# A change to a kernel

A Trainium2 kernel in raw Bass. Each change is traced through the code before it is run; then its result is given, and at the end why.

## The inputs

From the reference program:

~~~python
D_MODEL = 1024
BATCH = 1
SEQ = 256
DEPTH = 2
N_MIXERS = 2
D_FF = 4 * D_MODEL
NORM_EPS = 1e-6
GLA_HEADS = 4
GLA_DK = D_MODEL // 2 // GLA_HEADS
GLA_DV = D_MODEL // GLA_HEADS
GLA_GATE_RANK = 16
GLA_TAU = 16.0
GLA_CHUNK = 64
GLA_IN = 2 * GLA_HEADS * GLA_DK + 2 * D_MODEL + GLA_GATE_RANK
DIFF_HEADS = 8
DIFF_DH = D_MODEL // DIFF_HEADS // 2
DIFF_DV = 2 * DIFF_DH
DIFF_IN = 3 * D_MODEL
ROPE_THETA = 500000.0
ROPE_DIM = DIFF_DH // 4
Q_BLOCK = 128
N_GLA = (DEPTH + 1) // 2
N_DIFF = DEPTH // 2
EPS = 1e-6
BLOCK = 128
RET_HEADS = D_MODEL // 256
RET_DK = 256
RET_DV = 2 * RET_DK
RET_QK = RET_HEADS * RET_DK
RET_V = RET_HEADS * RET_DV
RET_IN = 2 * RET_QK + 2 * RET_V
ROPE_BASE = 10000.0
SB_HEADS = D_MODEL // 64
SB_DH = 64
SB_IN = 3 * SB_HEADS * SB_DH
D_FF_2 = 2816
CONV_W = 3
_drawn_inputs = setup_inputs
def setup_inputs(seed=0):
    out = dict(first_inputs(seed))
    for name, value in second_inputs(seed + 1).items():
        if name != "x":
            out[name + "_2"] = value
    return out
def setup_inputs(seed=0):
    import zlib
    import numpy as np
    out = dict(_drawn_inputs(seed))
    spreads = {}
    factors = {'gla_b_a': 3.28,
     'gla_b_r': 8.0,
     'gla_norm_g': 3.488,
     'diff_subln_g': 3.161,
     'sb_norm_2': 5.107,
     'ffn_norm_2': 3.095,
     'ffn_conv_b_2': 3.135,
     'final_norm_2': 2.82}
    for name, (base, spread) in spreads.items():
        noise = np.random.default_rng([zlib.crc32(name.encode()), seed]).standard_normal(out[name].shape)
        drawn = base * np.exp(spread * noise) if base else spread * noise
        out[name] = __import__('jax').numpy.asarray(drawn.astype(out[name].dtype))
    for name, factor in factors.items():
        out[name] = (out[name] * factor).astype(out[name].dtype)
    return out
~~~

## The kernel

This version passes the check below. Parts that the changes do not touch are left out, as marked.

~~~python
import math
import numpy as np
import concourse.bass as bass
from concourse import mybir
from contextlib import ExitStack
P = 128
T = 256
TT = T // P
D = 1024
KT = D // P
DEPTH = 2
F_MLP = 4 * D
EPS = 1e-6
GH_, GDK, GDV, GCH = 4, 128, 256, 64
GRANK, GTAU = 16, 16.0
DH_, DDH, DDV = 8, 64, 128
# ... lines 17 to 22 left out
NSLOT = 4
CHUNK = 2048
# ... lines 25 to 34 left out
C_DQ = C_M0 + 2 * UNITS
C_DK, C_DV, C_DO = C_DQ + 4, C_DQ + 8, C_DQ + 12
# ... lines 37 to 49 left out
ADA_RING = 4
# ... lines 51 to 57 left out
COL_CONV = COL_BA + GH_
NCOL = COL_CONV + 2 * 2 * FT * (CONV + 1)
S_ID = 0
# ... lines 61 to 73 left out
        self.sem, self.n = sem, 0
# ... lines 75 to 78 left out
def build(nc, x_d, pos_d, stream_d, ada_d, cols_d, shp_d, retc_d, wa_d, wa2_d, br_d, gng_d, lam_d, sub_d,
# ... lines 80 to 85 left out
    with ctx:
        def sb(name, shape, dt=f32):
            return ctx.enter_context(nc.sbuf_tensor(name, shape, dt))
        def sem(name):
            return ctx.enter_context(nc.semaphore(name))
        raw = sb("raw", [P, NSLOT, CHUNK])
        w_hi = sb("w_hi", [P, NSLOT, CHUNK], f32r)
        w_lo = sb("w_lo", [P, NSLOT, CHUNK], f32r)
        x = sb("x", [P, TT, D])
        h_hi = sb("h_hi", [P, KT, T], f32r)
        h_lo = sb("h_lo", [P, KT, T], f32r)
        row = sb("row", [P, D])
        acc = sb("acc", [P, D])
        ada_offset = nc.sbuf_base
        ada = sb("ada", [P, ADA_RING, D])
# ... lines 101 to 107 left out
        sub = sb("sub", [P, DDV])
# ... lines 109 to 113 left out
        el = sb("el", [P, GH_ * 4])
        stat = sb("stat", [P, 2, 16])
        arena_offset = nc.sbuf_base
        arena = sb("arena", [P, 12 * 1024])
        A0 = arena_offset
        def at(name, word, shape, dt=f32):
            return nc.alloc_sbuf_tensor_at(name, [P, *shape], dt, offset=A0 + 4 * word)
        xn = at("xn", 0, [TT, D])
        h32 = at("h32", 2048, [KT, T])
        nd = at("nd", 4096, [TT, P])
        sq_out = at("sq_out", 4352, [TT, D])
        g_eb = at("g_eb", 0, [GH_, T])
        g_en = at("g_en", 1024, [GH_, T])
        g_es = at("g_es", 2048, [GH_, T])
        g_q = at("g_q", 3072, [GH_, TT, 2, P])
        g_ki = at("g_ki", 5120, [GH_, T])
        g_ks = at("g_ks", 6144, [GH_, T])
        g_w2 = at("g_w2", 6144, [GH_ * GDK])
# ... lines 132 to 135 left out
        srow = at("srow", 7168, [D])
        g_v = at("g_v", 7168, [TT, D])
        g_r = at("g_r", 9216, [TT, D])
        g_z = at("g_z", 9216, [GH_, T])
        g_t = at("g_t", 10240, [GH_, T])
        g_b = at("g_b", 11264, [GH_, T])
        g_kst = at("g_kst", 11264, [GH_, TT, P])
        g_sm = at("g_sm", 0, [GH_, TT, P])
        g_st = at("g_st", 1024, [2, 3, GDV])
        g_o = at("g_o", 5120, [TT, D])
# ... lines 146 to 152 left out
        d_q = at("d_q", 0, [TT, D])
        d_k = at("d_k", 2048, [TT, D])
        d_v = at("d_v", 4096, [TT, D])
        d_qt = at("d_qt", 6144, [KT, T])
        d_kt = at("d_kt", 8192, [KT, T])
        d_rt = at("d_rt", 10240, [4, TT, 16, 8])
        d_p = at("d_p", 0, [3, 2, 3 * P])
# ... lines 160 to 165 stand in the diff
        ang = at("ang", 10752, [4, TT, 8])
        r_q = at("r_q", 0, [KT, T])
        r_k = at("r_k", 2048, [KT, T])
        r_v = at("r_v", 4096, [TT, RH_ * RDV])
        r_g = at("r_g", 8192, [TT, RH_ * RDV])
        y_hi = at("y_hi", 0, [KT, T], f32r)
        y_lo = at("y_lo", 2048, [KT, T], f32r)
        A1 = ada_offset
        def in_ada(name, word, shape):
            return nc.alloc_sbuf_tensor_at(name, [P, *shape], f32, offset=A1 + 4 * word)
# ... lines 176 to 181 left out
        s_v = at("s_v", 4096, [TT, D])
        s_b = at("s_b", 6144, [3, 2, 2, 3 * P])
        ps = ctx.enter_context(nc.psum_tensor("ps", [P, 8, 512], f32))
        ident = shp[:, S_ID:S_ID + P]
# ... lines 186 to 188 left out
        used = [sem(f"used{i}") for i in range(NSLOT)]
        ada_in = [sem(f"ada_in{i}") for i in range(ADA_RING)]
        early_in = [sem(f"early_in{i}") for i in range(2 * NSLOT)]
        ada_more = [sem(f"ada_more{i}") for i in range(ADA_RING)]
# ... lines 193 to 211 left out
        y_part = sem("y_part")
        tr_done = sem("tr_done")
        hh_done = sem("hh_done")
        hl_done = sem("hl_done")
        x_done = sem("x_done")
        y_act = sem("y_act")
# ... lines 218 to 247 left out
        o_done = sem("o_done")
# ... lines 249 to 259 left out
        dtr_act = sem("dtr_act")
        ds_mm = sem("ds_mm")
        ds_max = sem("ds_max")
        ds_exp = sem("ds_exp")
        da_done = sem("da_done")
        dat_mm = sem("dat_mm")
        dat_done = sem("dat_done")
        do_mm = sem("do_mm")
        do_act = sem("do_act")
        drs = sem("drs")
        rs_mm = sem("rs_mm")
        rsm_done = sem("rsm_done")
        ro_mm = sem("ro_mm")
        rsq = sem("rsq")
        rrs = sem("rrs")
        ry = sem("ry")
        z_ready = sem("z_ready")
        sln = sem("sln")
# ... lines 278 to 294 left out
        (TR_N0, TR_GO, TR_N1, TR_N2, TR_DO, TR_N3, TR_N4, TR_RA, TR_RB, TR_N5, TR_N6, TR_N7) = range(12)
        (Y_GV, Y_GR, Y_GOUT, Y_M0, Y_DQ, Y_DK, Y_DV, Y_DOUT, Y_M1, Y_RV0, Y_RV1, Y_RG0, Y_RG1, Y_ROUT, Y_F0,
         Y_SV, Y_SOUT, Y_F1) = range(18)
        BY_ACT = [Y_GV, Y_DQ, Y_DK, Y_DV, Y_RV0, Y_RV1, Y_RG0, Y_RG1, Y_SV]
# ... lines 299 to 301 left out
        Y_LAST = [C_GQ - 1, C_GO - 1, C_M0 - 1, C_DQ - 1, C_DK - 1, C_DV - 1, C_DO - 1, C_M1 - 1, C_RQ - 1,
                  C_RV + 3, C_RG - 1, C_RG + 3, C_RO - 1, C_F0 - 1, C_SQ - 1, C_SO - 1, C_F1 - 1, NCHUNK - 1]
        def y_read(y, bank):
            if y in BY_ACT:
                return y_act, 4 * BY_ACT.index(y) + bank + 1
            return y_dve, 4 * BY_DVE.index(y) + bank + 1
# ... lines 308 to 311 left out
        def early_slot(s):
            r = s - ADA_RING
            if 0 <= r < 2 * NSLOT:
                return raw[:, r // 2, (r % 2) * D:(r % 2 + 1) * D], early_in[r], 16
            return ada[:, s % ADA_RING, :], ada_in[s % ADA_RING], 16 if s < ADA_RING else 32
        def slot_visit(c):
            return c if isinstance(c, tuple) else (c % NSLOT, c // NSLOT)
        def multiplied(c):
            s, v = slot_visit(c)
            return used[s], v + 1
        def ffn_chunk(c0, g, part):
            if part == 2:
# ... lines 324 to 330 stand in the diff
            k = ap.shape[1]
            return ap.rearrange("p (o k) -> p o k", o=1).to_broadcast([P, n, k])
        @block.sync
        def _(sp):
            sp.dma_start(cols[:, :], cols_d).then_inc(cols_in, 16)
            for s in range(2 * KT):
                part, k = s % 2, s // 2
                if s >= ADA_RING + 2 * NSLOT:
                    if part:
                        sp.wait_ge(ada_pe, (s - 2 * NSLOT - ADA_RING) // 2 + 1)
                    else:
                        sp.wait_ge(ada_step, s - 2 * NSLOT - ADA_RING + 2)
# ... lines 343 to 349 left out
            for c in range(NSLOT):
                sp.wait_ge(ada_step, ADA_RING + 2 * c + 2)
                sp.wait_ge(ada_pe, ADA_RING // 2 + c + 1)
# ... lines 353 to 366 left out
        def _(pool):
# ... lines 368 to 382 left out
            def ada_load(s):
                pool.wait_ge(ada_step, s - ADA_RING + 1)
                pool.dma_start(ada[:, s % ADA_RING, :], ada_d[s * P:(s + 1) * P, :]).then_inc(ada_more[s % ADA_RING], 16)
# ... lines 386 to 388 left out
            for s in range(2 * KT, 2 * KT + ADA_RING):
                ada_load(s)
            pool.wait_ge(hl_done, 4)
            pool.memset(g_q[:, :, :, :, :], 0.0).then_inc(qzero, 1)
            for s in range(2 * KT + ADA_RING, 5 * KT):
                ada_load(s)
            pool.wait_ge(*y_read(Y_GR, 3))
            gate_bias(0)
            for h in range(GH_):
                pool.wait_ge(gsq_done, 2 * h + 2)
                inverse_rms(stat[:, 1, 2 * h:2 * h + 2], stat[:, 0, 2 * h:2 * h + 2], 2, GDV).then_inc(grs_done, 1)
            norm(1)
            with pool.Fori(0, MLP_BODIES) as i:
                for k in range(KT):
                    pool.wait_ge(ada_step, i * KT + (5 * KT + k - ADA_RING + 1))
                    pool.dma_start(ada[:, k % ADA_RING, :], ada_d[bass.ds((i * KT + (5 * KT + k)) * P, P), :])\
# ... lines 405 to 416 stand in the diff
            for s in range(11 * KT + ADA_RING, ADA_STEPS):
                ada_load(s)
            pool.wait_ge(ada_step, ADA_STEPS)
            pool.dma_start(retc[:, :], retc_d).then_inc(retc_in, 16)
            pool.wait_ge(ada_mm, ADA_PARTS)
            pool.dma_start(acc[:, :], fg_d).then_inc(fg_in, 16)
# ... lines 423 to 425 left out
            for h in range(RH_):
                pool.wait_ge(rsq, 2 * h + 2)
                inverse_rms(stat[:, 1, 2 * h:2 * h + 2], stat[:, 0, 2 * h:2 * h + 2], 2, RDV).then_inc(rrs, 1)
# ... lines 429 to 431 left out
        def _(act):
            ac = Count(act_chain)
            def hi(c):
                if not isinstance(c, tuple) and c >= NCHUNK:
                    return
                s, v = slot_visit(c)
                act.wait_ge(raw_in[s], v * 16 + 16)
                if isinstance(c, tuple) or v:
                    act.wait_ge(used[s], v)
                act.activation(w_hi[:, s, :], raw[:, s, :], ACT.Copy).then_inc(hi_done[s], 1)
            def squares(k, x_count, dst=sq_out):
                for n in range(4):
# ... lines 444 to 449 left out
                    act.activation(dst[:, t, part], x[:, t, part], ACT.Square, scale=D ** -0.5,
                                   accum_out=ssq[:, 2 * half + t:2 * half + t + 1]).then_inc(ssq_done, 1)
# ... lines 452 to 455 left out
            def norm_rows(stage, scale_col, bias_col):
                for b in range(4):
                    act.wait_ge(tr_done, 4 * stage + b + 1)
                    for j in range(2):
                        kt = 2 * b + j
                        last = act.activation(h32[:, kt, :], ps[:, 4 + b, j * T:(j + 1) * T], ACT.Identity,
                                              bias=bias_col(kt) if bias_col else 0.0, scale=scale_col(kt))
                    if b == 3:
                        ac.inc(last)
                        act.wait_ge(act_chain, ac.n)
                        last = act.activation(h_hi[:, 2 * b:2 * b + 2, :], h32[:, 2 * b:2 * b + 2, :], ACT.Copy)
                    last.then_inc(hh_done, 1)
            def split_stage(stage, dst):
                for b in range(4):
                    act.wait_ge(tr_done, 4 * stage + b + 1)
                    act.activation(dst[:, 2 * b:2 * b + 2, :].rearrange("p k t -> p (k t)"), ps[:, 4 + b, :],
                                   ACT.Copy).then_inc(hh_done, 1)
            def read_y(y, dst, scale=1.0, func=ACT.Copy):
                for b in range(4):
                    act.wait_ge(*y_written(y, b))
                    act.activation(dst[:, b // 2, (b % 2) * 512:(b % 2 + 1) * 512], ps[:, b, :], func, scale=scale)\
                        .then_inc(y_act, 1)
            def gate_row():
                act.wait_ge(gate_mm, 1)
                for j in range(2):
                    last = act.activation(row[:, j * 512:(j + 1) * 512], ps[:, 6 + j, :], ACT.Copy, scale=-1.0)
# ... lines 482 to 487 left out
            act.activation(g_wah[:, :], g_wa[:, :], ACT.Copy).then_inc(wah_done, 1)
# ... lines 489 to 494 left out
            act.activation(maskr[:, 0:P], ident, ACT.Copy)
            act.activation(maskr[:, P:4 * P], shp[:, S_CAUS:S_CAUS + 3 * P], ACT.Copy).then_inc(mask_done, 1)
            act.wait_ge(ada_pe, KT)
            for j in range(2):
                act.activation(srow[0:1, j * 512:(j + 1) * 512], ps[0:1, 2 + j, :], ACT.Copy).then_inc(srow_done, 1)
            hi(0)
            act.wait_ge(gsc_done, 1)
            norm_rows(TR_N0, lambda kt: gsc[:, kt:kt + 1], lambda kt: mod[:, SH_T * KT + kt:SH_T * KT + kt + 1])
# ... lines 503 to 517 left out
            read_y(Y_GV, g_v)
            for c in range(C_GV + 3, C_GR + 2):
                hi(c + 4)
            for b in range(2):
                act.wait_ge(kt_mm, b + 1)
                act.activation(g_kst[:, 2 * b:2 * b + 2, :, :].rearrange("p h t k -> p (h t k)"), ps[:, 6 + b, :],
                               ACT.Copy).then_inc(kst_done, 1)
            for c in range(C_GR + 2, C_GO):
                hi(c + 4)
            for b in range(4):
                act.wait_ge(*y_read(Y_GR, b))
                g = g_r[:, b // 2, (b % 2) * 512:(b % 2 + 1) * 512]
                act.activation(g, g, ACT.Silu).then_inc(silu_done, 1)
            for h in range(GH_):
                act.wait_ge(go_mm, h + 1)
                for t in range(TT):
                    k = 2 * h + t
                    act.activation(h_hi[:, k, :], ps[:, h, t * GDV:(t + 1) * GDV], ACT.Square,
                                   accum_out=stat[:, 0, k:k + 1]).then_inc(gsq_done, 1)
            split_stage(TR_GO, h_hi)
# ... lines 538 to 540 left out
            norm(1, X_GLA, TR_N1, C_GO + 7, lambda kt: gsc[:, KT + kt:KT + kt + 1],
                 lambda kt: mod[:, SH_C * KT + kt:SH_C * KT + kt + 1])
            def mlp(layer, c0):
                B = UNITS * layer
                def unit(u, par, later, c):
# ... lines 546 to 548 left out
                    act.activation(m_r[:, par, :], ps[:, 4 + par, :], ACT.Relu).then_inc(relu_done, 1)
                    act.wait_ge(relu_done, u + 1)
                    act.activation(hid_hi[:, par, :, :].rearrange("p f t -> p (f t)"), m_r[:, par, :], ACT.Square)\
# ... lines 552 to 573 left out
            norm(2, X_M0, TR_N2, C_DQ + 3, lambda kt: gsc[:, 2 * KT + kt:2 * KT + kt + 1],
                 lambda kt: mod[:, (6 + SH_T) * KT + kt:(6 + SH_T) * KT + kt + 1])
            def d_features(dst, n):
                for b in range(4):
                    act.wait_ge(dtr, n + b + 1)
                    act.activation(dst[:, 2 * b:2 * b + 2, :].rearrange("p k t -> p (k t)"), ps[:, 4 + b, :],
                                   ACT.Copy).then_inc(dtr_act, 1)
            for c in range(C_DQ, C_DQ + 3):
                hi(c + 4)
            read_y(Y_DQ, d_q, DDH ** -0.5)
            for c in range(C_DQ + 3, C_DK + 3):
                hi(c + 4)
# ... lines 586 to 597 stand in the diff
                for i in range(2):
                    for t, first, n in ((1, 0, 2 * P), (0, 2 * P, P)):
                        k = 2 * i + t
                        last = act.activation(d_p[:, r, i, first:first + n], ps[:, d_bank(h) + i, first:first + n],
                                              ACT.Exp, bias=d_st[:, r, 0, k:k + 1], accum_out=d_st[:, r, 1, k:k + 1])
# ... lines 603 to 624 stand in the diff
            mlp(1, C_M1)
            squares(4, X_M1)
            norm(5, X_FG, TR_N4, C_RQ + 3, lambda kt: cols[:, COL_RET + kt:COL_RET + kt + 1], None)
            for c in range(C_RQ, C_RV + 3):
                hi(c + 4)
            read_y(Y_RV0, r_v[:, :, 0:D])
            for c in range(C_RV + 3, C_RV + 7):
                hi(c + 4)
            read_y(Y_RV1, r_v[:, :, D:2 * D])
            for c in range(C_RV + 7, C_RG + 3):
                hi(c + 4)
            read_y(Y_RG0, r_g[:, :, 0:D], 1.0, ACT.Silu)
            def r_squares(first):
                for k in range(first, first + 4):
# ... lines 639 to 641 left out
                    act.activation(r_sq[:, :], ps[:, 4 + k % 4, :], ACT.Square, accum_out=stat[:, 0, k:k + 1])\
# ... lines 643 to 646 left out
            split_stage(TR_RA, y_hi)
# ... lines 648 to 650 left out
            read_y(Y_RG1, r_g[:, :, D:2 * D], 1.0, ACT.Silu)
            hi(C_RO + 3)
            hi(C_RO + 4)
            split_stage(TR_RB, h_hi)
            for c in range(C_RO + 1, C_RO + 7):
                hi(c + 4)
            norm(6, X_RET, TR_N5, C_RO + 11, lambda kt: cols[:, COL_FFN + kt:COL_FFN + kt + 1], None)
# ... lines 658 to 682 left out
            norm(7, X_F0, TR_N6, C_SQ + 3, lambda kt: cols[:, COL_SB + kt:COL_SB + kt + 1], None)
            for n in range(2 * KT // 2):
                act.wait_ge(*multiplied(C_SQ + n))
                dst, m = (s_q, n) if n < 4 else (s_k, n - 4)
                act.activation(dst[:, 2 * m:2 * m + 2, :].rearrange("p k t -> p (k t)"), ps[:, 4 + n % 4, :], ACT.Copy,
# ... lines 688 to 706 left out
            def s_out(p):
                act.wait_ge(so_mm, p + 1)
                act.activation(h_hi[:, p, :], ps[:, so_bank(p), 0:T], ACT.Copy).then_inc(so_hi, 1)
            s_log(0)
            s_log(1)
            read_y(Y_SV, s_v)
# ... lines 713 to 723 left out
            norm(8, X_SB, TR_N7, C_SO + 7, lambda kt: cols[:, COL_FFN + KT + kt:COL_FFN + KT + kt + 1], None)
# ... lines 725 to 727 left out
        def _(dve):
# ... lines 729 to 732 left out
            def lo(c):
                if not isinstance(c, tuple) and c >= NCHUNK:
                    return
                s, v = slot_visit(c)
                dve.wait_ge(hi_done[s], v + 1)
                dve.tensor_tensor(w_lo[:, s, :], raw[:, s, :], w_hi[:, s, :].bitcast(f32), ALU.subtract)\
                    .then_inc(lo_done[s], 1)
            def add_step(s, k, place, landed, fill, inc=1):
                dve.wait_ge(landed, fill)
                for half, done in ((slice(0, 512), ada_half), (slice(512, D), ada_step)):
# ... lines 743 to 749 left out
            def steps(first, n):
                for s in range(first, first + n):
                    if s % KT == 0:
                        dve.wait_ge(ada_mm, s // KT)
                    add_step(s, s % KT, ada[:, s % ADA_RING, :], ada_more[s % ADA_RING], 16 * ((s - 2 * KT) // ADA_RING + 1))
            def finish_part(p, bank):
                dve.wait_ge(ada_mm, p + 1)
                dve.tensor_tensor(mod[:, p * KT:(p + 1) * KT], ps[:, bank, 0:KT],
                                  cols[:, COL_ADAB + p * KT:COL_ADAB + (p + 1) * KT], ALU.add).then_inc(mod_done, 1)
# ... lines 759 to 768 left out
            def norm_diag(k, t):
                dve.wait_ge(rstd_done, TT * k + t + 1)
                dve.tensor_scalar(nd[:, t, :], ident, rstd[:, t:t + 1], None, ALU.mult).then_inc(nd_done, 1)
            def norm_split(stage):
                for b in range(4):
                    pair = slice(2 * b, 2 * b + 2)
                    dve.wait_ge(hh_done, 4 * stage + b + 1)
                    if b < 3:
                        link(dve.tensor_copy(h_hi[:, pair, :], h32[:, pair, :]))
                    dve.tensor_tensor(h_lo[:, pair, :], h32[:, pair, :], h_hi[:, pair, :].bitcast(f32), ALU.subtract)\
                        .then_inc(hl_done, 1)
            def split_stage(stage, dst, src_hi):
                for b in range(4):
                    dve.wait_ge(hh_done, 4 * stage + b + 1)
                    dve.tensor_tensor(dst[:, 2 * b:2 * b + 2, :].rearrange("p k t -> p (k t)"), ps[:, 4 + b, :],
                                      src_hi[:, 2 * b:2 * b + 2, :].rearrange("p k t -> p (k t)").bitcast(f32),
                                      ALU.subtract).then_inc(hl_done, 1)
# ... lines 786 to 800 left out
            def add_gated(y, gate, norm):
                dve.wait_ge(*gate)
                for b in range(4):
# ... lines 804 to 808 left out
                    dve.wait_ge(*y_read(y, b))
# ... lines 810 to 856 left out
            dve.tensor_tensor(g_wal[:, :], g_wa[:, :], g_wah[:, :].bitcast(f32), ALU.subtract).then_inc(wal_done, 1)
# ... lines 858 to 940 left out
            steps(4 * KT + 2, 2)
# ... lines 942 to 953 left out
            for h in range(GH_):
                if h + 2 < GH_:
                    state(h + 2)
                dve.wait_ge(grs_done, h + 1)
                for t in range(TT):
                    last = dve.scalar_tensor_tensor(g_o[:, t, h * GDV:(h + 1) * GDV], ps[:, h, t * GDV:(t + 1) * GDV],
                                                    stat[:, 1, 2 * h + t:2 * h + t + 1],
                                                    g_r[:, t, h * GDV:(h + 1) * GDV], ALU.mult, ALU.mult)
                last.then_inc(o_done, 1)
            split_stage(TR_GO, h_lo, h_hi)
            lo(C_GR + 7)
            steps(4 * KT + 4, 4)
# ... lines 966 to 973 left out
            def mlp(layer, c0, with_ada):
                B = UNITS * layer
                def unit(u, par):
                    dve.wait_ge(relu_done, u + 1)
                    dve.tensor_tensor(m_sq[:, par, :], m_r[:, par, :], m_r[:, par, :], ALU.mult).then_inc(sq_done, 1)
                    dve.wait_ge(sq_done, u + 1)
                    dve.wait_ge(sqh_done, u + 1)
                    dve.tensor_tensor(hid_lo[:, par, :, :].rearrange("p f t -> p (f t)"), m_sq[:, par, :],
                                      hid_hi[:, par, :, :].rearrange("p f t -> p (f t)").bitcast(f32), ALU.subtract)\
# ... lines 983 to 985 left out
                if layer == 1:
                    steps(11 * KT, 2)
                unit(B + 1, 1)
                lo(c0 + 5)
                if layer == 1:
                    steps(11 * KT + 2, 3)
                lo(c0 + 6)
                if layer == 1:
                    steps(11 * KT + 5, 3)
                with dve.Fori(0, MLP_BODIES) as it:
                    for j in range(MLP_UNROLL):
                        unit(it * MLP_UNROLL + (B + 2 + j), j % 2)
                        for q in range(2):
                            c = c0 + 7 + 2 * j + q
                            lo((c % NSLOT, it * 2 + c // NSLOT))
                            if with_ada and j < 2:
                                for k in (4 * j + 2 * q, 4 * j + 2 * q + 1):
                                    if k == 0:
                                        dve.wait_ge(ada_mm, it + 5)
                                    add_step(it * KT + (5 * KT + k), k, ada[:, k % ADA_RING, :],
                                             ada_more[k % ADA_RING],
                                             it * 32 + 16 * ((3 * KT + k) // ADA_RING + 1))
# ... lines 1008 to 1029 left out
            def rotate(q, done):
# ... lines 1031 to 1044 left out
                each(ALU.subtract, a1, r[0], r[1])
                each(ALU.add, a2, r[2], r[3]).then_inc(done, 1)
                dve.wait_ge(done, 1)
            for e in range(3):
                lo(C_DQ + e + 4)
                steps(8 * KT + 2 * e, 2)
            lo(C_DQ + 7)
            steps(8 * KT + 6, 2)
            dve.wait_ge(rope_done, 1)
            dve.wait_ge(*(y_read(Y_DQ, 3)))
            rotate(d_q, rope_q)
            for e in range(4):
                lo(C_DK + e + 4)
                if e == 1:
                    finish_part(8, 4)
                    steps(9 * KT, 4)
                if e > 1:
# ... lines 1062 to 1074 stand in the diff
                m = d_st[:, r, 0, :].rearrange("p (i t) -> p i t", i=2)
                dve.tensor_reduce(m[:, :, 1], ps[:, b:b + 2, 0:2 * P], AX, ALU.max, negate=True)
                dve.tensor_reduce(m[:, :, 0], ps[:, b:b + 2, 2 * P:3 * P], AX, ALU.max, negate=True).then_inc(ds_max, 1)
            def d_combine(h):
                r, par = h % 3, h % 2
                dve.wait_ge(ds_exp, h + 1)
                link(dve.reciprocal(d_st[:, r, 2, :], d_st[:, r, 1, :]))
                dve.tensor_scalar(d_st[:, r, 2, 2:4], d_st[:, r, 2, 2:4], lamc[:, 0:1], None, ALU.mult)
                if h >= 2:
                    dve.wait_ge(dat_mm, h - 1)
                parts = ((1, 0, 2 * P), (0, 2 * P, P))
                for t, a, n in parts:
                    last = dve.tensor_scalar(d_a[:, par, a:a + n], d_p[:, r, 0, a:a + n],
                                             d_st[:, r, 2, t:t + 1], None, ALU.mult)
                link(last)
                for t, a, n in parts:
                    last = dve.scalar_tensor_tensor(d_a[:, par, a:a + n], d_p[:, r, 1, a:a + n],
                                                    d_st[:, r, 2, 2 + t:3 + t], d_a[:, par, a:a + n],
                                                    ALU.mult, ALU.add)
                last.then_inc(da_done, 1)
            def d_transposed(h):
                dve.wait_ge(dat_mm, h + 1)
                if h >= 2:
                    dve.wait_ge(do_mm, h - 1)
                dve.tensor_copy(d_at[:, h % 2, :], ps[:, 1, 0:3 * P]).then_inc(dat_done, 1)
            def d_scale(h):
                dve.wait_ge(drs, h + 1)
                for t in range(TT):
                    o = d_o[:, t, h * DDV:(h + 1) * DDV]
# ... lines 1104 to 1126 stand in the diff
            add_gated(Y_DOUT, (mod_done, 6 + GA_T + 1), 3)
            norm_split(TR_N3)
            lo(C_DO + 6)
            lo(C_DO + 7)
            mlp(1, C_M1, False)
            add_gated(Y_M1, (mod_done, 6 + GA_C + 1), 4)
            dve.wait_ge(fg_in, 16)
# ... lines 1134 to 1144 left out
            for n in range(2 * RH_):
# ... lines 1146 to 1151 left out
                dve.tensor_tensor(dst[:, 2 * h, :], r_t[:, 0, 0, :], r_t[:, 1, 1, :], ALU.subtract)
# ... lines 1153 to 1164 left out
            def r_gated(h):
                dve.wait_ge(rrs, h + 1)
                for t in range(TT):
                    k = 2 * h + t
                    dve.wait_ge(*y_read((Y_RG0, Y_RG1)[h // 2], 2 * t + h % 2))
                    g = r_g[:, t, h * RDV:(h + 1) * RDV]
                    dve.scalar_tensor_tensor(g, ps[:, 4 + k % 4, :], stat[:, 1, k:k + 1], g, ALU.mult, ALU.mult)\
# ... lines 1172 to 1175 left out
            split_stage(TR_RA, y_lo, y_hi)
# ... lines 1177 to 1182 left out
            split_stage(TR_RB, h_lo, h_hi)
# ... lines 1184 to 1199 left out
            def ffn(layer, c0):
# ... lines 1201 to 1213 left out
                for g in range(GROUPS):
                    G = GROUPS * layer + g
                    par = g % 2
# ... lines 1217 to 1221 left out
                    link(dve.tensor_tensor(f_p[:, par, :, :], f_cv[:, par, 0, :, :], f_cv[:, par, 1, :, :], ALU.mult))
                    link(dve.tensor_copy(hid_hi[:, par, :, :], f_p[:, par, :, :]))
                    dve.tensor_tensor(hid_lo[:, par, :, :], f_p[:, par, :, :], hid_hi[:, par, :, :].bitcast(f32),
                                      ALU.subtract).then_inc(hid_done, 1)
# ... lines 1226 to 1243 left out
            def s_lo(p):
                dve.wait_ge(so_hi, p + 1)
                dve.tensor_tensor(h_lo[:, p, :], ps[:, so_bank(p), 0:T], h_hi[:, p, :].bitcast(f32), ALU.subtract)\
# ... lines 1247 to 1270 left out
        def _(pe):
            def chunk_ready(c):
                s, v = slot_visit(c)
                pe.wait_ge(hi_done[s], v + 1)
                pe.wait_ge(lo_done[s], v + 1)
                return s
            def rows(c, lhs_hi, lhs_lo, start, stop, bank_free=None):
                s = chunk_ready(c)
                def step(k, t, n, p):
# ... lines 1280 to 1282 left out
                    lhs = (lhs_hi, lhs_hi, lhs_lo)[p](k, t)
# ... lines 1284 to 1299 left out
                last.then_inc(used[s], 1)
            def h_rows(c, i, n, bank_free=None, hb=h_hi, lb=h_lo, fresh=None):
                kt = 2 * (i % 4)
                if fresh is not None:
                    pe.wait_ge(hl_done, 4 * fresh + i % 4 + 1)
                rows(c, lambda k, t: hb[:, kt + k, t * P:(t + 1) * P], lambda k, t: lb[:, kt + k, t * P:(t + 1) * P],
                     i == 0, i == n - 1, bank_free)
            def cols_chunk(c, bank, fresh=None):
                s = chunk_ready(c)
                for f in range(2):
                    out = ps[:, bank, f * T:(f + 1) * T]
                    for kt in range(KT):
                        if fresh is not None and f == 0 and kt % 2 == 0:
                            pe.wait_ge(hl_done, 4 * fresh + kt // 2 + 1)
# ... lines 1314 to 1318 left out
                last.then_inc(used[s], 1)
            def transposes(stage, src, ready):
                for b in range(4):
                    pe.wait_ge(*ready(b))
                    if stage == TR_RB:
                        pe.wait_ge(hl_done, 4 * TR_RA + b + 1)
                    for j in range(2):
                        for t in range(TT):
                            kt = 2 * b + j
                            last = pe.transpose(ps[:, 4 + b, j * T + t * P:j * T + (t + 1) * P],
                                                src[:, t, kt * P:(kt + 1) * P], ident)
                    last.then_inc(tr_done, 1)
            def norm(n):
                for t in range(TT):
                    pe.wait_ge(nd_done, TT * n + t + 1)
                    for kt in range(KT):
# ... lines 1335 to 1337 left out
                        if t == TT - 1 and j == 1:
                            last.then_inc(tr_done, 1)
# ... lines 1340 to 1378 left out
            for kt in range(KT):
                out = ps[0:GRANK, 4, 0:T]
                if kt % 2 == 0:
                    pe.wait_ge(hl_done, 4 * TR_N0 + kt // 2 + 1)
                pe.matmul(out, wa(g_wah, kt), h_hi[:, kt, :], start=kt == 0, stop=False)
                pe.matmul(out, wa(g_wah, kt), h_lo[:, kt, :], start=False, stop=False)
                last = pe.matmul(out, wa(g_wal, kt), h_hi[:, kt, :], start=False, stop=kt == KT - 1)
            last.then_inc(a_mm, 1)
            h_rows(C_GV, 0, 4, lambda b: (mod_done, 2))
            pe.wait_ge(a_done, 1)
            for h in range(GH_):
# ... lines 1390 to 1392 left out
            for i in range(1, 4):
                h_rows(C_GV + i, i, 4)
# ... lines 1395 to 1402 left out
            h_rows(C_GR, 0, 4, lambda b: y_read(Y_GV, b))
            h_rows(C_GR + 1, 1, 4)
# ... lines 1405 to 1415 left out
            for b in range(2):
                for h in (2 * b, 2 * b + 1):
                    for t in range(TT):
                        o = ((h % 2) * 2 + t) * P
                        last = pe.transpose(ps[:, 6 + b, o:o + P], g_ks[:, h, t * P:(t + 1) * P], ident)
                last.then_inc(kt_mm, 1)
            h_rows(C_GR + 2, 2, 4)
            def chunk_states(h):
                if h < 2:
                    pe.wait_ge(sm_done, 2)
                    pe.wait_ge(kst_done, 2)
                    pe.wait_ge(*y_read(Y_GV, 3))
# ... lines 1428 to 1435 left out
            def g_output(h):
                pe.wait_ge(st_done, h + 1)
                pe.wait_ge(*y_read(Y_GR, h))
# ... lines 1439 to 1447 left out
            h_rows(C_GR + 3, 3, 4)
            for h in range(GH_):
                g_output(h)
                if h + 2 < GH_:
                    chunk_states(h + 2)
            transposes(TR_GO, g_o, lambda b: (o_done, b + 1))
            h_rows(C_GO, 0, 4, fresh=TR_GO)
            h_rows(C_GO + 1, 1, 4, fresh=TR_GO)
            h_rows(C_GO + 2, 2, 4, fresh=TR_GO)
            pe.wait_ge(hl_done, 4 * (TR_GO + 1))
            pe.wait_ge(mod_done, GA_T)
            row_gate(0)
            h_rows(C_GO + 3, 3, 4)
            norm(1)
            def mlp(layer, c0, with_ada, stage):
                B = UNITS * layer
                def up(u, par, c, later, fresh=None):
                    if later:
                        pe.wait_ge(relu_done, u - 1)
                    cols_chunk(c, 4 + par, fresh)
                def down(u, par, c, start, stop):
                    pe.wait_ge(hid_done, u + 1)
                    rows(c, lambda k, t: hid_hi[:, par, k, t * P:(t + 1) * P],
                         lambda k, t: hid_lo[:, par, k, t * P:(t + 1) * P], start, stop)
# ... lines 1472 to 1497 left out
            def d_transposes(src, n):
                for b in range(4):
                    if n:
                        pe.wait_ge(dtr_act, b + 1)
                    for j in range(2):
                        for t in range(TT):
                            kt = 2 * b + j
                            last = pe.transpose(ps[:, 4 + b, j * T + t * P:j * T + (t + 1) * P],
                                                src[:, t, kt * P:(kt + 1) * P], ident)
                    last.then_inc(dtr, 1)
            for i in range(4):
                h_rows(C_DQ + i, i, 4, fresh=TR_N2)
            for i in range(4):
                h_rows(C_DK + i, i, 4, lambda b: y_read(Y_DQ, b))
# ... lines 1512 to 1515 left out
            d_transposes(d_q, 0)
            h_rows(C_DV, 0, 4, lambda b: y_read(Y_DK, b))
            pe.wait_ge(dtr_act, 1)
            sum_part(9, 4)
            h_rows(C_DV + 1, 1, 4)
            pe.wait_ge(rope_k, 1)
# ... lines 1522 to 1531 stand in the diff
                    pe.matmul(ps[:, b, T:T + P], d_qt[f, h, 0:P], d_kt[f, h, 0:P], start=False, stop=True,
                              skip_group_check=True)
                    last = pe.matmul(ps[:, b, P:3 * P], maskr[:, 0:P], maskr[:, P:3 * P], start=False, stop=True,
                                     skip_group_check=True)
# ... lines 1536 to 1566 stand in the diff
            norm(3)
            mlp(1, C_M1, False, TR_N3)
            norm(4)
            for n in range(2 * RH_):
                if n >= 4:
                    pe.wait_ge(c_dve, N_C_RET + n - 3)
                cols_chunk(C_RQ + n, 4 + n % 4, None if n else TR_N4)
            for i in range(4):
                h_rows(C_RV + i, i, 4)
            for i in range(4):
                h_rows(C_RV + 4 + i, i, 4, lambda b: y_read(Y_RV0, b))
# ... lines 1578 to 1585 left out
            for i in range(4):
                h_rows(C_RG + i, i, 4, lambda b: y_read(Y_RV1, b))
# ... lines 1588 to 1596 left out
            g_rows = lambda i: h_rows(C_RG + 4 + i, i, 4, lambda b: y_read(Y_RG0, b))
# ... lines 1598 to 1601 left out
            transposes(TR_RA, r_g[:, :, 0:D], lambda b: (ry, 4))
            g_rows(2)
            pe.wait_ge(hl_done, 4 * (TR_RA + 1))
            r_outputs(4)
            g_rows(3)
            for i in range(2):
                h_rows(C_RO + i, i, 8, lambda b: y_read(Y_RG1, b), y_hi, y_lo)
            transposes(TR_RB, r_g[:, :, D:2 * D], lambda b: (ry, 2 * (b // 2) + 6))
            for i in range(2, 4):
                h_rows(C_RO + i, i, 8, None, y_hi, y_lo)
            for i in range(4, 8):
                h_rows(C_RO + i, i, 8, fresh=TR_RB)
# ... lines 1614 to 1636 left out
            for i in range(3):
                h_rows(C_SV + i, i, 4)
            def s_scores(p):
                if p >= 3:
                    pe.wait_ge(sexp, p - 2)
                for i in range(2):
                    f, b = slice(i * SDH, (i + 1) * SDH), s_bank(p) + i
                    pe.matmul(ps[:, b, 0:T], s_k[f, p, 0:P], s_q[f, p, :], start=True, stop=True)
                    pe.matmul(ps[:, b, T:T + P], s_k[f, p, P:T], s_q[f, p, P:T], start=False, stop=True,
                              skip_group_check=True)
                    for first in (0, T):
                        last = pe.matmul(ps[:, b, first:first + P], maskr[:, 0:P], maskr[:, 3 * P:4 * P],
                                         start=False, stop=True, skip_group_check=True)
                last.then_inc(z_ready, 1)
            def s_weights(p):
                pe.wait_ge(spm, p + 1)
                for i in range(2):
                    sums, b = s_b[:, p % 3, 1, i, :], s_bank(p) + i
                    pe.matmul(ps[:, b, 0:3 * P], shp[:, S_NU:S_NU + P], sums, start=False, stop=True,
                              skip_group_check=True)
                    last = pe.matmul(ps[:, b, P:2 * P], shp[:, S_NO:S_NO + P], sums[:, 2 * P:3 * P], start=False,
                                     stop=True, skip_group_check=True)
# ... lines 1659 to 1673 left out
            h_rows(C_SV + 3, 3, 4)
            s_weights(0)
            pe.wait_ge(*y_read(Y_SV, 3))
# ... lines 1677 to 1684 left out
            for i in range(4):
                pe.wait_ge(so_lo, 2 * i + 2)
                h_rows(C_SO + i, i, 4)
# ... lines 1688 to 1797 left out
~~~

## The check

Each version is built for the chip and then run in the instruction-level simulator with its race detector on. The run must end, and the outputs must be finite and agree with the reference within bounds. A version can fail by a data race, a semaphore race, a deadlock, NaN or inf, wrong values, a read of memory that it has not written, or a refusal by the build. The simulator fills memory that was never written with NaN and refuses most reads of bytes that still belong to an earlier tile.

## Change 1, to the kernel above

~~~diff
--- before.py
+++ after.py
@@ -160,6 +160,7 @@
         d_a = at("d_a", 2304, [2, 3 * P])
         d_at = at("d_at", 3072, [2, 3 * P])
         d_st = at("d_st", 3840, [3, 3, 4])
+        d_sq = nc.alloc_sbuf_tensor_at("d_sq", [P, 2, TT, P], f32, offset=nc.sbuf_base)
         d_o = at("d_o", 10240, [TT, D])
         lamv = at("lamv", 10240, [256])
         lamp = at("lamp", 10496, [2, 64])
@@ -324,7 +325,7 @@
                 return c0 + 3 * GROUPS - 1 if g == GROUPS - 1 else ffn_chunk(c0, g + 1, 1) + 1
             return c0 + (part if g == 0 else 3 * g - 1 + part)
         def d_bank(h):
-            return (2, 4, 6)[h % 3]
+            return 6 if h == 1 else 4
         def s_bank(p):
             return (4, 6, 2)[p % 3]
         def bcast(ap, n):
@@ -405,12 +406,12 @@
                         .then_inc(ada_more[k % ADA_RING], 16)
             norm(2)
             gate_bias(1)
-            for s in range(8 * KT, 10 * KT + 6 + ADA_RING):
+            for s in range(8 * KT, 10 * KT + 4 + ADA_RING):
                 ada_load(s)
             for h in range(DH_):
                 pool.wait_ge(do_act, h + 1)
                 inverse_rms(stat[:, 1, 2 * h:2 * h + 2], stat[:, 0, 2 * h:2 * h + 2], 2, DDV).then_inc(drs, 1)
-            for s in range(10 * KT + 6 + ADA_RING, 11 * KT + ADA_RING):
+            for s in range(10 * KT + 4 + ADA_RING, 11 * KT + ADA_RING):
                 ada_load(s)
             norm(3)
             gate_bias(2)
@@ -586,12 +587,10 @@
             read_y(Y_DK, d_k)
             hi(C_DK + 7)
             d_features(d_qt, 0)
-            hi(C_DV + 4)
-            hi(C_DV + 5)
+            hi(C_DO)
             d_features(d_kt, 4)
-            hi(C_DV + 6)
             act.preload_act_table_set("natural_log_exp_and_others")
-            read_y(Y_DV, d_v)
+            hi(C_DO + 1)
             def d_exp(h):
                 act.wait_ge(ds_max, h + 1)
                 r = h % 3
@@ -603,22 +602,33 @@
                 last.then_inc(ds_exp, 1)
             def d_out(h):
                 act.wait_ge(do_mm, h + 1)
-                out = ps[:, 0, (h % 2) * T:(h % 2 + 1) * T].rearrange("p (t k) -> p t k", t=TT)
+                out = ps[:, 4:6, 3 * P:4 * P]
                 for t in range(TT):
-                    act.activation(h_lo[:, 2 * (h % 2) + t, 0:DDV], out[:, t, :], ACT.Square,
+                    act.activation(d_sq[:, h % 2, t, :], out[:, t, :], ACT.Square,
                                    accum_out=stat[:, 0, 2 * h + t:2 * h + t + 1])
                 act.activation(d_o[:, :, h * DDV:(h + 1) * DDV], out, ACT.Copy).then_inc(do_act, 1)
-            for h in range(3):
-                d_exp(h)
-            hi(C_DV + 7)
+            def d_pair(b):
+                act.wait_ge(tr_done, 4 * TR_DO + b + 1)
+                act.activation(h_hi[:, 2 * b:2 * b + 2, :].rearrange("p k t -> p (k t)"), ps[:, 7, :], ACT.Copy)\
+                    .then_inc(hh_done, 1)
+            d_exp(0)
+            d_exp(1)
+            hi(C_DO + 2)
+            read_y(Y_DV, d_v)
+            d_exp(2)
+            hi(C_DO + 3)
             for h in range(DH_):
+                if h % 2 and h > 1:
+                    d_pair(h // 2 - 1)
                 d_out(h)
                 if h + 3 < DH_:
                     act.wait_ge(da_done, h + 1)
                     d_exp(h + 3)
-            split_stage(TR_DO, h_hi)
-            for c in range(C_DO, C_DO + 3):
-                hi(c + 4)
+                if h == 5:
+                    hi(C_DO + 4)
+            hi(C_DO + 5)
+            d_pair(3)
+            hi(C_DO + 6)
             act.wait_ge(gsc_done, 4)
             norm(3, X_DIFF, TR_N3, C_DO + 7, lambda kt: gsc[:, 3 * KT + kt:3 * KT + kt + 1],
                  lambda kt: mod[:, (6 + SH_C) * KT + kt:(6 + SH_C) * KT + kt + 1])
@@ -1062,13 +1072,11 @@
                     steps(9 * KT + 2 * e, 2)
             dve.wait_ge(*(y_read(Y_DK, 3)))
             rotate(d_k, rope_k)
-            for e in range(4):
-                if e < 3:
-                    lo(C_DV + e + 4)
-                if e == 0:
-                    finish_part(9, 4)
-                if e < 2:
-                    steps(10 * KT + 3 * e, 3)
+            finish_part(9, 4)
+            lo(C_DO)
+            steps(10 * KT, 2)
+            lo(C_DO + 1)
+            steps(10 * KT + 2, 2)
             def d_maxima(h):
                 dve.wait_ge(ds_mm, h + 1)
                 b, r = d_bank(h), h % 3
@@ -1104,23 +1112,36 @@
                     last = dve.scalar_tensor_tensor(o, o, stat[:, 1, 2 * h + t:2 * h + t + 1], sub[:, :],
                                                     ALU.mult, ALU.mult)
                 last.then_inc(o_done, 1)
+            def d_pair(b):
+                dve.wait_ge(hh_done, 4 * TR_DO + b + 1)
+                dve.tensor_tensor(h_lo[:, 2 * b:2 * b + 2, :].rearrange("p k t -> p (k t)"), ps[:, 7, :],
+                                  h_hi[:, 2 * b:2 * b + 2, :].rearrange("p k t -> p (k t)").bitcast(f32),
+                                  ALU.subtract).then_inc(hl_done, 1)
             d_maxima(0)
             d_maxima(1)
             d_combine(0)
+            d_combine(1)
+            lo(C_DO + 2)
             d_maxima(2)
             for h in range(DH_):
+                if h % 2 and h > 1:
+                    d_pair(h // 2 - 1)
                 d_transposed(h)
-                if h + 1 < DH_:
-                    d_combine(h + 1)
+                if h + 2 < DH_:
+                    d_combine(h + 2)
                 if h + 3 < DH_:
                     d_maxima(h + 3)
                 if h >= 1:
                     d_scale(h - 1)
+                if h == 4:
+                    lo(C_DO + 3)
+                if h == 5:
+                    steps(10 * KT + 4, 2)
+                if h == 6:
+                    steps(10 * KT + 6, 2)
             d_scale(DH_ - 1)
-            split_stage(TR_DO, h_lo, h_hi)
-            lo(C_DV + 7)
-            steps(10 * KT + 6, 2)
             lo(C_DO + 4)
+            d_pair(3)
             norm_scale(3, 6 + SC_C)
             lo(C_DO + 5)
             row_gate(1)
@@ -1522,10 +1543,9 @@
             pe.wait_ge(mod_done, 10)
             d_transposes(d_k, 4)
             h_rows(C_DV + 2, 2, 4)
-            h_rows(C_DV + 3, 3, 4)
             def d_scores(h):
-                if h >= 3:
-                    pe.wait_ge(ds_exp, h - 2)
+                if h >= 2:
+                    pe.wait_ge(ds_exp, 1 if h == 2 else h)
                 for i in range(2):
                     f, b = slice(i * DDH, (i + 1) * DDH), d_bank(h) + i
                     pe.matmul(ps[:, b, 0:T], d_qt[f, h, P:T], d_kt[f, h, :], start=True, stop=True)
@@ -1536,31 +1556,64 @@
                 last.then_inc(ds_mm, 1)
             pe.wait_ge(mask_done, 1)
             pe.wait_ge(dtr_act, 8)
-            pe.wait_ge(*y_read(Y_DV, 3))
-            for h in range(3):
-                d_scores(h)
-            for h in range(DH_):
-                par = h % 2
+            d_scores(0)
+            d_scores(1)
+            h_rows(C_DV + 3, 3, 4)
+            d_scores(2)
+            def d_turn(h):
                 pe.wait_ge(da_done, h + 1)
                 if h:
                     pe.wait_ge(dat_done, h)
+                else:
+                    pe.wait_ge(ds_exp, 2)
                 for j in range(3):
-                    last = pe.transpose(ps[:, 1, j * P:(j + 1) * P], d_a[:, par, j * P:(j + 1) * P], ident)
+                    last = pe.transpose(ps[:, 6, j * P:(j + 1) * P], d_a[:, h % 2, j * P:(j + 1) * P], ident)
                 last.then_inc(dat_mm, 1)
-                if h + 3 < DH_:
-                    d_scores(h + 3)
+            def d_output(h):
                 pe.wait_ge(dat_done, h + 1)
                 if h:
                     pe.wait_ge(do_act, h)
+                else:
+                    pe.wait_ge(*y_read(Y_DV, 3))
                 v = lambda t: d_v[:, t, h * DDV:(h + 1) * DDV]
-                o = lambda t: ps[:, 0, par * T + t * P:par * T + (t + 1) * P]
-                pe.matmul(o(1), d_at[:, par, 0:P], v(0), start=True, stop=False)
-                pe.matmul(o(1), d_at[:, par, P:2 * P], v(1), start=False, stop=True)
-                pe.matmul(o(0), d_at[:, par, 2 * P:3 * P], v(0), start=True, stop=True).then_inc(do_mm, 1)
-            transposes(TR_DO, d_o, lambda b: (o_done, GH_ + 2 * b + 2))
-            h_rows(C_DO, 0, 4, fresh=TR_DO)
-            h_rows(C_DO + 1, 1, 4, fresh=TR_DO)
-            h_rows(C_DO + 2, 2, 4, fresh=TR_DO)
+                o = lambda t: ps[:, 4 + t, 3 * P:4 * P]
+                a = lambda j: d_at[:, h % 2, j * P:(j + 1) * P]
+                pe.matmul(o(1), a(0), v(0), start=True, stop=False, skip_group_check=True)
+                pe.matmul(o(1), a(1), v(1), start=False, stop=True, skip_group_check=True)
+                pe.matmul(o(0), a(2), v(0), start=True, stop=True, skip_group_check=True).then_inc(do_mm, 1)
+            def d_pair(b):
+                pe.wait_ge(o_done, GH_ + 2 * b + 2)
+                if b:
+                    pe.wait_ge(hl_done, 4 * TR_DO + b)
+                for j in range(2):
+                    for t in range(TT):
+                        kt = 2 * b + j
+                        last = pe.transpose(ps[:, 7, j * T + t * P:j * T + (t + 1) * P],
+                                            d_o[:, t, kt * P:(kt + 1) * P], ident)
+                last.then_inc(tr_done, 1)
+            def do_half(b, k):
+                if k == 0:
+                    pe.wait_ge(hl_done, 4 * TR_DO + b + 1)
+                s = chunk_ready(C_DO + b)
+                for t in range(TT):
+                    for p in range(3):
+                        for n in range(2):
+                            lhs = (h_hi, h_hi, h_lo)[p][:, 2 * b + k, t * P:(t + 1) * P]
+                            w = (w_hi, w_lo, w_hi)[p][:, s, k * D + n * 512:k * D + (n + 1) * 512]
+                            last = pe.matmul(ps[:, 2 * t + n, :], lhs, w, start=b == 0 and k == 0 and p == 0, stop=False)
+                if k:
+                    last.then_inc(used[s], 1)
+            for h in range(DH_):
+                if h % 2 and h > 1:
+                    d_pair(h // 2 - 1)
+                d_turn(h)
+                if h + 3 < DH_:
+                    d_scores(h + 3)
+                d_output(h)
+                if h >= 3:
+                    do_half((h - 3) // 2, (h - 3) % 2)
+            d_pair(3)
+            do_half(2, 1)
             pe.wait_ge(hl_done, 4 * (TR_DO + 1))
             row_gate(1)
             h_rows(C_DO + 3, 3, 4)
~~~

### Trace

1. The diff, in order.
- `d_sq`: new SBUF tensor [P,2,TT,P] f32, 2048 bytes per partition at `nc.sbuf_base`.
- `d_bank`: head 1 uses banks 6 and 7, every other head 4 and 5.
- Pool: the ada loads before the `do_act` loop end two earlier.
- ACT: `hi` calls, `read_y(Y_DV)`, `d_out` (now banks 4:6, columns 3P:4P, squares into `d_sq`) and `d_pair` on bank 7.
- DVE: `finish_part(9,4)`, `lo` and `steps` move; `d_pair` is added; `d_combine` runs two heads ahead.
- PE: new waits in `d_scores`; `C_DV+3` moves; `d_turn` uses bank 6, `d_output` banks 4 and 5, `d_pair` bank 7, `do_half` banks 0-3.

2. Ada ring. Does the shorter Pool run starve DVE? The last early load is s = 10*KT+7, waiting for `ada_step` >= 10*KT+4. DVE reaches that with `steps(10 * KT, 2)` and `steps(10 * KT + 2, 2)`. Steps 10*KT+4 to +7, at h=5 and h=6, need only loads already issued. The next load, s = 10*KT+8, follows the `do_act` loop, and none of those DVE steps needs it. The counts agree.

3. Score banks. `d_scores(2)` reuses banks 4 and 5 and waits `ds_exp` >= 1, so head 0 has been read. `d_scores(3)` waits 3 and `d_scores(7)` waits 7, each naming the previous head's exp. `d_turn(0)` writes bank 6 after `ds_exp` >= 2, which frees head 1's banks. Bank 7 is next written by `d_pair(0)` at h=3, later in PE order.

4. Weight chunks. C_DO = C_DV+4, so `hi(C_DO)` waits for `used` of C_DV, and PE's `h_rows(C_DV, 0, 4, ...)` needs only the `Y_DK` reads that ACT has already made. `hi(C_DO+3)` needs C_DV+3, multiplied between `d_scores(1)` and `d_scores(2)`. `hi(C_DO+4)` at h=5 needs `do_half(0,1)`, at PE's h=4; `hi(C_DO+5)` needs `do_half(1,1)` at h=6; `hi(C_DO+6)` needs `do_half(2,1)`, which PE issues after `d_pair(3)`. No cycle here.

5. Pairs. PE's `d_pair(0)` at h=3 waits `o_done` >= GH_+2, which is `d_scale(1)`, run in DVE's h=2 trip. That trip first needs `ds_exp` 5 (ACT's h=1 trip) and `ds_mm` 6 (PE's h=2 trip), both earlier. A middle trip, h=5: `d_pair(1)` needs `d_scale(3)` from DVE's h=4 trip. The last, `d_pair(3)`, needs `d_scale(7)`, after the DVE loop. DVE's `lo(C_DO + 4)` before it needs ACT's h=5 trip only. Bank 7 is rewritten only after `hl_done` of the previous pair. The waits can all be met.

6. Output projection. For `do_half`, (h-3)//2 and (h-3)%2 give (0,0), (0,1), (1,0), (1,1), (2,0) for h=3..7, then (2,1). Each bank 2*t+n sees start=True once, at b=0, k=0, p=0. Chunk C_DO+3 follows through `h_rows` with i=3, so each chunk is added once. Banks 0-3 were freed by `pe.wait_ge(*y_read(Y_DV, 3))` in `d_output(0)`.

7. Producer and reader of the transposed weights. PE now writes `ps[:, 6, j * P:(j + 1) * P]` and increments `dat_mm`. Who reads bank 6? The printed `d_transposed`, in a region that no hunk touches, is `dve.tensor_copy(d_at[:, h % 2, :], ps[:, 1, 0:3 * P])`. It waits for `dat_mm` and then copies bank 1. No printed DVE or ACT line in this phase reads bank 6 after `d_maxima(1)` and `d_exp(1)`.

8. What bank 1 holds. At h=0 it holds the V projection: `h_rows(C_DV + 3, 3, 4)` precedes `d_turn(0)` on PE, so the bank is written and finite. It stays V for h=1 and h=2, and for h=3, because `do_half(0,0)` follows `d_output(3)`. From h=4 on it holds the partial output projection, since `do_half` writes bank 2*0+1 = 1. `d_output(h)` then uses 384 columns of those numbers as the attention matrices `a(0)`, `a(1)`, `a(2)`. Every head of the differential attention is wrong.

9. Could that read race instead? `d_transposed(4)` waits `dat_mm` >= 5, from `d_turn(4)`, after `do_half(0,0)` in PE order; the Trainium skill's TensorE page says matmuls complete in program order. `do_half(0,1)` comes after `d_output(4)`, which waits `dat_done` >= 5. The wrong read is therefore fenced on both sides from PE's writes. At h=0 ACT's `read_y(Y_DV)` may still be reading bank 1; that is a read beside a read, of bytes already complete.

10. Bank sharing in 4 and 5. After `d_scores(3)`, PE writes columns 3P:4P in `d_output(0)`, while DVE's `d_maxima(3)` reads columns 0:3P of the same banks with only `ds_mm` >= 4 behind it. ACT's `d_out(0)` can read them at that time too. Nothing printed orders `d_maxima(h+3)` against `d_output(h)`. The Trainium skill's PSUM page counts same bank and quadrant on two engines as a collision, disjoint columns included. The bytes are disjoint, so an overlap test by bytes stays silent; a bank test might not. `d_exp(h+3)` is ordered after `d_output(h)` by `do_mm`. `d_scores(h+3)` comes after `d_out(h-1)`, because exp h+2 follows it on ACT.

11. Written bits. `d_scores(h+3)` is complete before `o(1)` starts with start=True in bank 5. Clearing bits leaves the data, so the maxima still read valid scores. The two matmuls of `o(1)` have no other start between them in bank 5. The accumulation is sound.

12. `d_sq` space. The visible large tensors total 196608 bytes, and several allocations are left out, so the total cannot be formed; growth is 2048 bytes. Any later allocation over that range is also unseen. ACT writes `d_sq` and nothing printed reads it. The [P,2,128] view in `d_out` matches `d_o[:, :, ...]`.

13. Weighing. The bank 6 and bank 1 mismatch is met on every schedule and spoils all eight heads, and the sub-norm rescales but does not repair it. The unordered sharing of banks 4 and 5 is a possible earlier report if the detector goes by bank. The `d_sq` placement is a small risk of refusal. The forecast is finite wrong values, with a bank conflict second.

Verdict before the run: it gives wrong values (chance of passing: 2 in 100).

### Result

The version failed with a data race.

~~~text
PsumBankConflict: PSUM bank conflict (core 0): DVE READ(ps) and the earlier Activation READ(ps) both use PSUM bank 1, partitions 0-31, and nothing orders them: the earlier instruction is Activation instruction #198 and engine DVE is only synchronized with Activation instructions through #196.
Prior Instruction I-933 : ACT Activation wait:S[y_part]>=20 out=[dt.float32@d_v_83_set+512:[[2048, 128], [1, 512]]] in=[dt.float32@ps_set+512:[[4096, 128], [1, 512]], 0, 1, 0] func=ActivationFunctionType.Copy  update:S[y_act]++1
Current Instruction I-2839 : DVE TensorCopy wait:S[dat_mm]>=1 out=[dt.float32@d_at_89_set:[[768, 128], [1, 384]]] in=[dt.float32@ps_set+512:[[4096, 128], [1, 384]]]  update:S[dat_done]++1
~~~

## Trying a fix

Step 7 found it: DVE I-2839 copies bank 1, though `d_turn` writes bank 6; ACT I-933 reads V there, the overlap step 9 excused. Banks 4 and 5 need step 10's missing order, plus `d_exp(7)` before `d_output(5)`, which otherwise waits only for `do_act` 5 and `dat_done` 6.

~~~diff
--- before.py
+++ after.py
@@ -1105,5 +1105,5 @@
                 if h >= 2:
                     dve.wait_ge(do_mm, h - 1)
-                dve.tensor_copy(d_at[:, h % 2, :], ps[:, 1, 0:3 * P]).then_inc(dat_done, 1)
+                dve.tensor_copy(d_at[:, h % 2, :], ps[:, 6, 0:3 * P]).then_inc(dat_done, 1)
             def d_scale(h):
                 dve.wait_ge(drs, h + 1)
@@ -1576,4 +1576,8 @@
                 else:
                     pe.wait_ge(*y_read(Y_DV, 3))
+                if h + 3 < DH_:
+                    pe.wait_ge(ds_max, h + 4)
+                else:
+                    pe.wait_ge(ds_exp, DH_)
                 v = lambda t: d_v[:, t, h * DDV:(h + 1) * DDV]
                 o = lambda t: ps[:, 4 + t, 3 * P:4 * P]
~~~

`dat_mm` and `dat_done` fence bank 6. The `ds_max` wait puts `d_maxima(h+3)` before `d_output(h)` and, through `do_mm`, before `d_out(h)`; its scores precede it on PE, so no cycle forms. For h of 5 and more, `ds_exp` 8 needs only ACT's h=4 trip, which needs `do_mm` 5. The `d_sq` placement and left-out lines remain risks, but a pass is likely. Chance of passing: 83 in 100.

The patched version passed the check.

The passing run clears the report, and reading bank 6 cures the wrong source; no run tested the waits alone, nor was the patched version run on a chip. The `ds_max` wait gives up overlapping `d_output(h)` with `d_maxima(h+3)`. The `ds_exp` wait is redundant, and the cause wrongly calls that order missing: `dat_done` 6 follows DVE's `d_pair(1)`, whose `hh_done` wait needs ACT's `d_pair(1)`, after `d_exp(7)`.

## Why change 1 failed

The rule is the PSUM skill page's: two engines in one bank and quadrant at the same time collide, reads against reads included. Before the change, `pe.wait_ge(*y_read(Y_DV, 3))` stood ahead of `d_scores(0)`, so every V read preceded the first transposes; it now follows `d_turn(0)`. By that page, reads that overlap mostly return wrong data. Whether these overlap in time on a chip was not measured, but bank 1 feeds wrong attention weights on any schedule.

The trace in hindsight. Step 9 went wrong. It saw this very pair and closed it with "that is a read beside a read, of bytes already complete", assuming that two reads cannot conflict, although step 10 cited the bank rule. Steps 7 and 8 had the correct line and bank; their wrong values are real by the code but lie behind the earlier report. Step 13 ranked them first because it had dropped the h=0 pair and left open whether the detector goes by bank.

Step 10's second fault, `d_maxima(3)` against `d_output(0)` and `d_out(0)` in banks 4 and 5, stands by the printed waits but was not reached in the failing run. In the patched version `pe.wait_ge(ds_max, h + 4)` orders the maxima before the output's write, and `do_mm` carries that order on to ACT's reads.

To carry over. When a PSUM intermediate moves to another bank, follow its consumer's bank number too, and list every engine still using the old bank. Reads by ACT and DVE of one bank and quadrant must be ordered, for instance by a wait or a chain of waits, just as a write must.
